# A change to a kernel

A Trainium2 kernel in Tile. Each change is traced through the code before it is run; then its result is given, and at the end why.

## The inputs

From the reference program:

~~~python
D_MODEL = 2048
BATCH = 1
SEQ = 512
DEPTH = 1
MIX_WIDTH = D_MODEL
DIFF_WIDTH = MIX_WIDTH // 2
MLA_WIDTH = MIX_WIDTH - DIFF_WIDTH
DH_DIFF = 64
DV_DIFF = 2 * DH_DIFF
H_DIFF = DIFF_WIDTH // DV_DIFF
QK_NOPE = 128
QK_ROPE = 64
QK_HEAD = QK_NOPE + QK_ROPE
V_MLA = 128
H_MLA = MLA_WIDTH // V_MLA
Q_LORA = 512
KV_LORA = 256
ROPE_THETA = 10000.0
D_FF = ((8 * D_MODEL + 3 * 256 - 1) // (3 * 256)) * 256
REL_BUCKETS = 32
REL_MAX_DIST = 128
Q_BLOCK = 128
EPS = 1e-6
Q_DIFF_COLS = H_DIFF * 2 * DH_DIFF
K_DIFF_COLS = H_DIFF * 2 * DH_DIFF
V_DIFF_COLS = H_DIFF * DV_DIFF
IN_COLS = Q_DIFF_COLS + K_DIFF_COLS + V_DIFF_COLS + Q_LORA + KV_LORA + QK_ROPE
kernel_name = "hybrid_diffattn_mla_adaln_encoder"
_drawn_inputs = setup_inputs
def setup_inputs(seed: int = 0) -> dict:
    key = jax.random.key(seed)
    ks = jax.random.split(key, 24)
    f32 = jnp.float32
    L = DEPTH
    def w(k, shape, fan_in, scale=1.0):
        return jax.random.normal(k, shape, f32) * (scale * fan_in ** -0.5)
    def gain(k, shape):
        return 1.0 + 0.02 * jax.random.normal(k, shape, f32)
    return {
        "x": jax.random.normal(ks[0], (BATCH, SEQ, D_MODEL), f32),
        "c": jax.random.normal(ks[1], (BATCH, D_MODEL), f32),
        "rel_bias": 0.5 * jax.random.normal(ks[2], (REL_BUCKETS, H_DIFF), f32),
        "w_ada": w(ks[3], (L, D_MODEL, 6 * D_MODEL), D_MODEL, 0.5),
        "b_ada": 0.1 * jax.random.normal(ks[4], (L, 6 * D_MODEL), f32),
        "g_norm1": gain(ks[5], (L, D_MODEL)),
        "w_in": w(ks[6], (L, D_MODEL, IN_COLS), D_MODEL),
        "g_q_diff": gain(ks[7], (L, DH_DIFF)),
        "g_k_diff": gain(ks[8], (L, DH_DIFF)),
        "lambda_vecs": 0.1 * jax.random.normal(ks[9], (L, 4, DH_DIFF), f32),
        "g_subln": gain(ks[10], (L, DV_DIFF)),
        "g_q_a": gain(ks[11], (L, Q_LORA)),
        "w_q_b": w(ks[12], (L, Q_LORA, H_MLA * QK_HEAD), Q_LORA),
        "g_kv_a": gain(ks[13], (L, KV_LORA)),
        "w_kv_b": w(ks[14], (L, KV_LORA, H_MLA * (QK_NOPE + V_MLA)), KV_LORA),
        "g_q_mla": gain(ks[15], (L, QK_HEAD)),
        "g_k_mla": gain(ks[16], (L, QK_HEAD)),
        "w_out": w(ks[17], (L, MIX_WIDTH, D_MODEL), MIX_WIDTH),
        "g_norm2": gain(ks[18], (L, D_MODEL)),
        "w_gate": w(ks[19], (L, D_MODEL, D_FF), D_MODEL),
        "w_up": w(ks[20], (L, D_MODEL, D_FF), D_MODEL),
        "w_down": w(ks[21], (L, D_FF, D_MODEL), D_FF),
    }
def setup_inputs(seed=0):
    import zlib
    import numpy as np
    out = dict(_drawn_inputs(seed))
    spreads = {}
    factors = {'rel_bias': 3.503,
     'g_norm1': 8.0,
     'g_q_diff': 8.0,
     'g_k_diff': 8.0,
     'lambda_vecs': 8.0,
     'g_subln': 24.239,
     'g_q_a': 8.0,
     'w_q_b': 3.462,
     'g_kv_a': 8.0,
     'g_q_mla': 8.0,
     'g_k_mla': 8.0,
     'g_norm2': 8.0}
    for name, (base, spread) in spreads.items():
        noise = np.random.default_rng([zlib.crc32(name.encode()), seed]).standard_normal(out[name].shape)
        drawn = base * np.exp(spread * noise) if base else spread * noise
        out[name] = __import__('jax').numpy.asarray(drawn.astype(out[name].dtype))
    for name, factor in factors.items():
        out[name] = (out[name] * factor).astype(out[name].dtype)
    return out
~~~

## The kernel

This version passes the check below. Parts that the changes do not touch are left out, as marked.

~~~python
import math
from contextlib import ExitStack, nullcontext
import numpy as np
import concourse.bass as bass
import concourse.tile as tile
from concourse import mybir
from concourse._compat import with_exitstack
F32 = mybir.dt.float32
F32R = mybir.dt.float32r
AF = mybir.ActivationFunctionType
ALU = mybir.AluOpType
AX = mybir.AxisListType
PSUM = bass.MemoryType.PSUM
DRAM = bass.MemoryType.DRAM
P = 128
D = 2048
S = 512
NT = S // P
KC = D // P
H = 8
DFF = 5632
QL = 512
KVL = 256
ROPE = 64
NOPE = 128
QKH = 192
EPS = 1e-6
LAMBDA_INIT = 0.8 - 0.6 * math.exp(-0.3 * 0)
ORDERED = {mybir.EngineType.PE}
N_SLOTS = 45
T2_BUFS = 4
FIRST = 5
MODULATE = ((0, 2, (0, 0), (0, 0)), (2, 2, (0.0, 13.0), (13.5, 20.0)), (4, 4, (14.0, 36.0), (36.5, 41.5)),
            (8, 4, (38.0, 72.0), (73.0, 82.0)), (12, 4, (74.0, 112.0), (113.0, 124.0)))
BLOCKS = ((0, 2), (2, 2), (4, 4), (8, 4), (12, 4))
PARTS = (2, 4, 4, 4, 4, 4)
STRAIGHT = 2
X_SLOTS = 24
W_BUFS = 3
AHEAD = 2
PRODUCTS = (("B11", 0, "X"), ("B21", 2, "Z"), ("T2", 5, "X"), ("T1", 4, "W"), ("T3", 1, "X"), ("T4", 3, "Y"),
            ("B22", 6, "W"))
class Weights:
    def __init__(self, nc, pool, plan):
        self.nc, self.pool, self.plan = nc, pool, plan
        self.raw, self.parts, self.at = {}, {}, 0
        self.flip, self.busy = 0, 0
    def tile(self, kind):
        if kind == "raw":
            return self.pool.tile([P, 1024], F32, tag="raw", bufs=3, name="raw")
        return self.pool.tile([P, 1024], F32R, tag=kind, bufs=2, name=kind)
    def load(self, i):
        if i >= len(self.plan) or i in self.raw or i in self.parts:
            return
        _, shape, srcs, _ = self.plan[i]
        n = int(np.prod(shape))
        raw = self.tile("raw")
        if len(srcs.shape) == 3:
            self.nc.sync.dma_start(out=raw[:, :n].rearrange("p (k n) -> p k n", k=shape[0]), in_=srcs)
        else:
            rv = raw[:, :n].rearrange("p (k s n) -> p k s n", k=shape[0], s=3)
            for k in range(shape[0]):
                self.nc.sync.dma_start(out=rv[:, k], in_=srcs[:, k])
        self.raw[i] = raw
    def split(self, i):
        if i >= len(self.plan) or i in self.parts:
            return
        self.load(i)
        nc = self.nc
        _, shape, _, eng = self.plan[i]
        n = int(np.prod(shape))
        raw = self.raw.pop(i)
        hi, lo = self.tile("hi"), self.tile("lo")
        nc.scalar.copy(out=hi[:, :n], in_=raw[:, :n])
        if eng == "pool" and self.busy > 0:
            self.busy -= 1
            eng = "dve"
        if eng == "alt":
            self.flip ^= 1
            eng = "dve" if self.flip else "pool"
        e = nc.vector if eng == "dve" else nc.gpsimd
        e.tensor_tensor(out=lo[:, :n], in0=raw[:, :n], in1=hi[:, :n].bitcast(F32), op=ALU.subtract)
        self.parts[i] = tuple(w[:, :n].rearrange("p (k n) -> p k n", k=shape[0]) for w in (hi, lo))
    def get(self, key):
        i = self.at
        assert self.plan[i][0] == key, (self.plan[i][0], key)
        self.at += 1
        self.split(i)
        self.load(i + 1)
        self.split(i + 1)
        self.load(i + 2)
        return self.parts.pop(i)
class Filler:
    def __init__(self, gen):
        self.gen, self.debt, self.done = gen, 0.0, False
    def run(self, us):
        self.debt += us
        while self.debt > 0 and not self.done:
            t = next(self.gen, None)
            if t is None:
                self.done = True
            elif t == 0:
                self.debt = 0
            else:
                self.debt -= t
    def until(self, cond):
        while not cond() and not self.done:
            if next(self.gen, None) is None:
                self.done = True
    def finish(self):
        self.until(lambda: False)
def weight_plan(a):
    w_in = a["w_in"][0]
    qkv = w_in[:, 0:3 * H * P].rearrange("(k p) (s n) -> p k s n", p=P, s=3)
    plan = []
    def rows(w, r0, nk, c0, n):
        return w[r0:r0 + nk * P, c0:c0 + n].rearrange("(k p) n -> p k n", p=P)
    def add_in(h, j):
        plan.append((("in", h, j), [2, 384], qkv[:, 2 * j:2 * j + 2, :, h * P:(h + 1) * P],
                     "dve" if h < FIRST else "pool"))
    for k0, nk in BLOCKS:
        for h in range(FIRST):
            for j in range(k0 // 2, (k0 + nk) // 2):
                add_in(h, j)
    for h in range(FIRST, H):
        for j in range(KC // 2):
            add_in(h, j)
    c0 = 3 * H * P
    for i in range(2):
        for j in range(KC // 4):
            plan.append((("cq", i, j), [4, 256], rows(w_in, j * 512, 4, c0 + i * 256, 256), "pool"))
    for j in range(KC // 2):
        plan.append((("ckv", j), [2, 320], rows(w_in, j * 256, 2, c0 + QL, 320), "pool"))
    def add_out(b, j0, j1):
        for j in range(j0, j1):
            plan.append((("out", b, j), [2, 512], rows(a["w_out"][0], j * 256, 2, b * 512, 512), OUT_SPLIT if j < 4 and b != 1 else "dve"))
    for pr in range(4):
        for j in range(2):
            plan.append((("qb", pr, j), [2, 384], rows(a["w_q_b"][0], j * 256, 2, pr * 384, 384), "pool"))
        plan.append((("kvb", pr), [2, 512], rows(a["w_kv_b"][0], 0, 2, pr * 512, 512), "pool"))
        if pr == 1:
            add_out(2, 0, 4)
        elif pr == 3:
            add_out(3, 0, 4)
    add_out(0, 0, 8)
    add_out(1, 0, 8)
    add_out(2, 4, 8)
    add_out(3, 4, 8)
    for j in range(STRAIGHT):
        for k4 in range(4):
            for n in ("gate", "up"):
                plan.append(((n, j, k4), [4, 256], rows(a["w_" + n][0], k4 * 512, 4, j * 256, 256), "dve"))
    return plan
def down_plan(a):
    plan, j = [], 0
    for n in PARTS:
        for b in range(4):
            for q in range(n):
                src = a["w_down"][0][(j + q) * 256:(j + q + 1) * 256, b * 512:(b + 1) * 512]
                plan.append((("down", b, j + q), [2, 512], src.rearrange("(k p) n -> p k n", p=P), "dve"))
        j += n
    return plan
@with_exitstack
def hybrid_layer(ctx, tc, a, out):
    nc = tc.nc
    act, dve, pool, pe, sp = nc.scalar, nc.vector, nc.gpsimd, nc.tensor, nc.sync
    w_ada = a["w_ada"][0].rearrange("(p q) n -> p q n", q=KC)
    b_ada = a["b_ada"]
    x = a["x"][0]
    const = ctx.enter_context(tc.tile_pool(name="const", bufs=1))
    psum = ctx.enter_context(tc.tile_pool(name="psum", bufs=4, space=PSUM))
    dram = ctx.enter_context(tc.tile_pool(name="dram", bufs=1, space=DRAM))
    def open_pool(name, side="left"):
        p = tc.tile_pool(name=name, bufs=1, reuse_waits="tile", side=side)
        return p, p.__enter__()
    def close_pool(p):
        p[0].__exit__(None, None, None)
    wp_pool, big_pool = open_pool("wp", "right"), open_pool("big", "right")
    wp, big = wp_pool[1], big_pool[1]
    W = Weights(nc, wp, weight_plan(a))
    def slot(name, dt=F32R):
        return big.tile([P, S], dt, tag="A", bufs=N_SLOTS, name=name)
    def bank(tag, name):
        return psum.tile([P, 512], F32, tag=tag, name=name)
    turn, spare = [0], ["tmp"]
    def next_tag():
        turn[0] ^= 1
        return "tmp" if turn[0] else "acc"
    def f(ap):
        return ap.bitcast(F32)
    def tsl(t):
        return slice(t * P, (t + 1) * P)
    def mm3(o, ah, al, bh, bl, start, stop):
        pe.matmul(o, ah, bh, start=start, stop=False)
        pe.matmul(o, al, bh, start=False, stop=False)
        pe.matmul(o, ah, bl, start=False, stop=stop)
    ident = const.tile([P, P], F32, name="ident")
    sp.dma_start(out=ident, in_=a["ident"])
    c_col = const.tile([P, KC], F32, name="c_col")
    sp.dma_start(out=c_col, in_=a["c"][0].rearrange("(p q) -> p q", q=KC))
    act.activation(c_col, c_col, AF.Silu)
    ones = const.tile([P, 1], F32, name="ones")
    dve.memset(ones, 1.0)
    ones_r = const.tile([P, P], F32R, name="ones_r")
    act.activation(ones_r, ident, AF.Identity, scale=0.0, bias=ones)
    mhalf = const.tile([P, 4 * NT], F32, name="mhalf")
    dve.memset(mhalf, -0.5)
    def rsqrt(dst, src, scale, eps=EPS):
        n = src.shape[-1]
        pool.tensor_scalar(out=dst, in0=src, scalar1=scale, scalar2=eps, op0=ALU.mult, op1=ALU.add)
        pool.tensor_tensor(out=dst, in0=dst, in1=mhalf[:, :n], op=ALU.pow)
    sh = open_pool("sh")
    st = open_pool("st")
    stage = st[1].tile([P, P], F32, name="stage")
    (C_G1, C_BSH1, C_BSC1, C_G2, C_BSH2, C_BSC2, C_SUB, C_GQ, C_GK, C_QM, C_KM, C_QA, C_KVA, N_SMALL) = (
        0, 16, 32, 48, 64, 80, 96, 97, 98, 99, 100, 101, 105, 107)
    small = const.tile([P, N_SMALL], F32, name="small")
    def rows(r, src, n):
        sp.dma_start(out=stage[r:r + n, :], in_=src.rearrange("(r n) -> r n", n=P))
    N_FIRST = 48
    rows(C_G1, a["g_norm1"][0], 16)
    rows(C_BSH1, b_ada[0, 0:2 * D], 32)
    def scol(c, n=1):
        return small[:, c:c + n]
    anti = const.tile([P, P], F32, name="anti")
    G1 = const.tile([P, KC], F32, name="G1")
    SH1 = const.tile([P, KC], F32, name="SH1")
    G2 = const.tile([P, KC], F32, name="G2")
    SH2 = const.tile([P, KC], F32, name="SH2")
    nlam = const.tile([P, 1], F32, name="nlam")
    vecd = dram.tile([H, 1024], F32, name="vecd")
    rowd = dram.tile([1, D], F32, name="rowd")
    x1d = dram.tile([S, D], F32, name="x1d")
    actd = dram.tile([DFF // P, P, S], F32, name="actd")
    def keep_busy(tag, n):
        ps = bank(tag, "ps_busy")
        for _ in range(n):
            pe.matmul(ps[:, :P], ones_r, ones_r, start=True, stop=True)
    def ada_sum(raws, accs, col0, width, nq, bias=None):
        acc = accs()
        if bias is not None:
            pool.memset(acc[:, :width], 0.0)
            sp.dma_start(out=acc[0:1, :width], in_=bias)
        for j in range(KC // nq):
            raw = raws()
            raw = raw[:, :nq * width].rearrange("p (q n) -> p q n", q=nq)
            sp.dma_start(out=raw, in_=w_ada[:, nq * j:nq * (j + 1), col0:col0 + width])
            for i in range(nq):
                q = nq * j + i
                if bias is None and q == 0:
                    dve.tensor_scalar(out=acc[:, :width], in0=raw[:, i, :width], scalar1=c_col[:, 0:1], scalar2=None,
                                      op0=ALU.mult)
# ... lines 253 to 257 left out
    def ada_sums(raws, accs, p_scale, p_shift, k0, nk, nq, sums):
        for part in (p_scale, p_shift):
            acc = None
            for acc in ada_sum(raws, accs, part * D + k0 * P, nk * P, nq):
                if acc is None:
                    yield None
            sums.append(acc)
# ... lines 265 to 282 left out
    def ada_columns(sums, k0, nk, G, SH, cg, cbs, cbh):
        ks = slice(k0, k0 + nk)
        ps = bank(spare[0], "ps_ada")
        for i, acc in enumerate(sums):
            for m in range(nk):
                pe.matmul(ps[:, i * nk + m:i * nk + m + 1], acc[:, tsl(m)], ones, start=True, stop=True)
        dve.tensor_tensor(out=G[:, ks], in0=ps[:, 0:nk], in1=scol(cbs + k0, nk), op=ALU.add)
        dve.tensor_tensor(out=G[:, ks], in0=G[:, ks], in1=scol(cg + k0, nk), op=ALU.mult)
        dve.tensor_tensor(out=SH[:, ks], in0=ps[:, nk:2 * nk], in1=scol(cbh + k0, nk), op=ALU.add)
    def ada_row(raws, accs, part, c0, width, nq, tag, emit):
# ... lines 293 to 301 left out
        ps = bank(tag or spare[0], "ps_row")
        pe.matmul(ps[:, :width], ones_r, ah[:, :width], start=True, stop=False)
        pe.matmul(ps[:, :width], ones_r, al[:, :width], start=False, stop=True)
        emit(ps[:, :width], c0, width)
        yield None
    def raws0():
        return st[1].tile([P, 1024], F32, tag="araw", bufs=5, name="araw")
    def accs0(dt=F32):
        return st[1].tile([P, 1024], dt, tag="acc", bufs=2, name="adaacc")
    ssq1 = st[1].tile([P, NT, 4], F32, name="ssq1")
    rstd1 = st[1].tile([P, NT], F32, name="rstd1")
# ... lines 313 to 316 left out
    def modulation_sums(k0, nk):
        yield from ada_pair(raws0, accs0, 1, 0, k0, nk, sums1[k0])
    def evacuate(kc, ps, both):
        xt, hh, hl = slot("xt", F32), slot("hh"), slot("hl")
        if both:
            last_hh[0] = act.activation(hh, ps, AF.Identity, scale=G1[:, kc:kc + 1], bias=SH1[:, kc:kc + 1]).ins
            dve.tensor_scalar(out=xt, in0=ps, scalar1=G1[:, kc:kc + 1], scalar2=SH1[:, kc:kc + 1], op0=ALU.mult,
                              op1=ALU.add)
        else:
            act.activation(xt, ps, AF.Identity, scale=G1[:, kc:kc + 1], bias=SH1[:, kc:kc + 1])
            last_hh[0] = act.copy(out=hh, in_=xt).ins
        dve.tensor_tensor(out=hl, in0=xt, in1=f(hh), op=ALU.subtract)
        hT[kc] = (hh, hl)
    def turned(kc):
        ps = bank(spare[0], "ps_x")
        for t in range(NT):
            pe.transpose(ps[:, tsl(t)], xs[t][kc // 4][:, tsl(kc % 4)], ident)
        return ps
    def modulation(k0, nk):
        for b in range(1, 4):
            if k0 <= 4 * b - 2 < k0 + nk:
                with tc.issue_after(last_hh[0]):
                    for t in range(NT):
                        act.activation(xs[t][b], xs[t][b], AF.Copy, scale=rstd1[:, t:t + 1])
        ada_columns(sums1[k0], k0, nk, G1, SH1, C_G1, C_BSC1, C_BSH1)
        yield None
        for kc in range(k0, k0 + nk):
            evacuate(kc, turned(kc), False)
            yield None
    for i in range(16):
# ... lines 347 to 352 left out
    stage2 = st[1].tile([P, P], F32, name="stage2")
    def load_small():
        def rows(r, src, n):
            act.dma_start(out=stage2[r - N_FIRST:r - N_FIRST + n, :], in_=src.rearrange("(r n) -> r n", n=P))
# ... lines 357 to 367 left out
    def use_small():
        n = N_SMALL - N_FIRST
        ps = bank(spare[0], "ps_small")
        pe.transpose(ps[:, :n], stage2[:n, :], ident[:n, :n])
        dve.tensor_copy(out=small[:, N_FIRST:], in_=ps[:, :n])
        for c, n, s1, op in ((C_BSC2, 16, 1.0, ALU.add), (C_SUB, 1, 1.0 - LAMBDA_INIT, ALU.mult),
                             (C_GQ, 1, 0.125, ALU.mult), (C_QM, 1, QKH ** -0.5, ALU.mult)):
            dve.tensor_scalar(out=scol(c, n), in0=scol(c, n), scalar1=s1, scalar2=None, op0=op)
    for t in range(NT):
        for b in range(4):
            sq = st[1].tile([P, 512], F32, tag="sq", bufs=2, name="sq1")
# ... lines 379 to 399 left out
    def raw_tile(name="raw_in"):
        return sh[1].tile([P, 384], F32, tag="rin", bufs=16, name=name)
    def project(pss, lhs, width, chunks, k0=0, n=None, first=True, last=True, fine=False):
        n = len(lhs) if n is None else n
        kc = k0
# ... lines 405 to 407 left out
            def mm(t, i):
                hh, hl = lhs[kc + i]
                mm3(pss[t][:, :width], hh[:, tsl(t)], hl[:, tsl(t)], wh[:, i], wl[:, i],
                    first and kc + i == k0, last and kc + i == k0 + n - 1)
# ... lines 412 to 426 left out
    raw_in = {}
    def head_block(h, k0, nk, tag, fine=False):
        pss = [bank(tag, "ps_in") for _ in range(NT)]
        yield from project(pss, hT, 384, [("in", h, j) for j in range(k0 // 2, (k0 + nk) // 2)], k0, nk,
                           fine=fine)
        if k0 == 0:
            raw_in[h] = [raw_tile() if h < 4 else slot("raw_s", F32)[:, :384] for _ in range(NT)]
        for t in range(NT):
            if k0 == 0:
                act.copy(out=raw_in[h][t], in_=pss[t][:, :384])
            else:
                dve.tensor_tensor(out=raw_in[h][t], in0=raw_in[h][t], in1=pss[t][:, :384], op=ALU.add)
    def block(key, chunks, width):
        pss = [bank("acc", "ps_in") for _ in range(NT)]
        yield from project(pss, hT, width, chunks, fine=True)
        while sum(k not in range(4, FIRST) for k in raw_in) >= 4:
            yield 0
        r = [raw_tile() for _ in range(NT)]
        for t in range(NT):
            act.copy(out=r[t][:, :width], in_=pss[t][:, :width])
        raw_in[key] = r
    def lambda_scale():
        le = const.tile([P, 2], F32, name="le")
        lp = slot("lp", F32)[:, :128].rearrange("p (a b) -> p a b", a=2)
        dve.tensor_tensor(out=lp, in0=lv[:, 0:4:2, :], in1=lv[:, 1:4:2, :], op=ALU.mult)
        dve.tensor_reduce(out=le, in_=lp, axis=AX.X, op=ALU.add)
        act.activation(le, le, AF.Exp)
        dve.tensor_tensor(out=nlam, in0=le[:, 1:2], in1=le[:, 0:1], op=ALU.subtract)
        dve.tensor_scalar(out=nlam, in0=nlam, scalar1=-LAMBDA_INIT, scalar2=None, op0=ALU.add)
    rb = st[1].tile([32, H], F32, name="rb")
    oh = st[1].tile([32, 1024], F32, name="oh")
    lv = st[1].tile([P, 4, 64], F32, name="lv")
    def load_bias():
        act.dma_start(out=rb, in_=a["rel_bias"])
        act.dma_start(out=oh, in_=a["onehot"])
        act.dma_start(out=lv, in_=a["lambda_vecs"].broadcast_to([P, 4, 64]))
    def bias_strips():
        for i in range(2):
            ps = bank(spare[0], "ps_vec")
            pe.matmul(ps[0:H, :], rb, oh[:, i * 512:(i + 1) * 512], start=True, stop=True)
            vec = slot("vec", F32)
            dve.tensor_copy(out=vec[0:H, :], in_=ps[0:H, :])
            sp.dma_start(out=vecd[:, i * 512:(i + 1) * 512], in_=vec[0:H, :])
    def paced(gen, n, span):
        return [gen, n, 0, span]
    def run(g, at):
        gen, n, done, (start, end) = g
        due = n * min(1.0, max(0.0, (at - start) / (end - start)))
        while g[2] < due:
            g[2] += 1
            next(gen, None)
    at = 0.0
# ... lines 479 to 502 left out
    wk = open_pool("wk")
    def t2(name):
        return wk[1].tile([P, S], F32R, tag="T2", bufs=T2_BUFS, name=name)
    def p2(name):
        return wk[1].tile([P, S], F32, tag="P", bufs=6, name=name)
    def sm(n, tag, bufs=4):
        return const.tile([P, n], F32, tag=tag, bufs=bufs, name=tag)
    def at2(name):
        return wk[1].tile([P, S], F32R, tag=name, bufs=2, name=name)
    def dup_tile(name):
        return sh[1].tile([P, 2, 2, 64], F32, tag="dup", bufs=8, name=name)
    def split_v(src, own=False):
        vv = (wk if own else sh)[1].tile([P, 2, P], F32R, tag="v", bufs=2 if own else 8, name="v")
        act.copy(out=vv[:, 0, :], in_=src)
        dve.tensor_tensor(out=vv[:, 1, :], in0=src, in1=f(vv)[:, 0, :], op=ALU.subtract)
        return vv
    def split_t(ps, hi, lo, gain=None, r=slice(0, P)):
        if gain is None:
            act.copy(out=hi, in_=ps)
            dve.tensor_tensor(out=lo, in0=ps[r], in1=f(hi)[r], op=ALU.subtract)
        else:
            act.activation(hi, ps, AF.Copy, scale=small[:, gain:gain + 1])
            dve.scalar_tensor_tensor(out=lo, in0=ps[r], scalar=small[r, gain:gain + 1], in1=f(hi)[r],
                                     op0=ALU.mult, op1=ALU.subtract)
        return hi, lo
    klo = [wk[1].tile([P, S], F32R, tag="klo", bufs=2, name="klo") for _ in range(2)]
    for kl in klo:
        act.activation(kl.rearrange("p (a b) -> p a b", b=P), ident.unsqueeze(1).broadcast_to([P, 4, P]), AF.Copy, scale=0.0)
    def stacked(srcs, kind, new, gain=None, perm=None, kl=None):
        ps = bank("tmp", "ps_" + kind)
        for t in range(NT):
            pe.transpose(ps[:, tsl(t)], srcs[t].rearrange("p a b -> p (a b)"), ident if perm is None else perm)
        hi = new(kind + "2")
        if kind == "q":
            return split_t(ps, hi, hi[64:128, :], gain, slice(64, 128))
        split_t(ps, hi, klo[kl][0:64, :], gain, slice(0, 64))
        return hi, klo[kl]
# ... lines 540 to 555 left out
    def diff_norm(h):
        raw = raw_in.pop(h)
        ssq = sm(NT * 4, "ssq", 2)
        rs = sm(NT * 4, "rs", 2)
        for t in range(NT):
            sq = wk[1].tile([P, 384], F32, tag="sq", bufs=2, name="sq")[:, :256]
# ... lines 562 to 577 left out
    def load_strip(h):
        strip = wk[1].tile([P, 896], F32, tag="strip", bufs=1, name="strip")
        sp.dma_start(out=strip, in_=bass.AP(vecd.tensor, vecd.offset + h * 1024, [[1, P], [1, 896]]))
        strips[h] = strip
    class DiffHead:
        def __init__(self, h):
            self.h = h
            self.qd, self.kd, self.v = diff_norm(h)
            W.busy = NORM_BUSY
            self.Q, self.K, self.st4, self.zT = [], [], {}, []
        def operands(self, c):
            self.Q.append(stacked([q[:, c] for q in self.qd], "q", t2, C_GQ, anti)[0])
            self.K.append(stacked([k[:, c] for k in self.kd], "k", t2, C_GK, kl=c))
        def scores(self, qt):
# ... lines 592 to 595 left out
            for c in range(2):
                ps = bank("tmp", "ps_s")
                pe.matmul(ps, self.Q[c][:, tsl(qt)], self.K[c][0], start=True, stop=False)
                pe.matmul(ps, self.Q[c][:, tsl(qt)], self.K[c][1], start=False, stop=True)
                pm = p2("pm")
                o = 384 - 128 * qt
# ... lines 602 to 616 left out
        def trans(self, qt):
            ps = bank("tmp", "ps_aT")
            for kt in range(NT):
                pe.transpose(ps[:, tsl(kt)], self.st4[qt][0][:, tsl(kt)], ident)
            self.st4[qt] += split_t(ps, at2("aTh"), at2("aTl"))
        def values(self, qt):
            _, cf, ah, al = self.st4.pop(qt)
            pz = bank("tmp", "ps_z")
            for kt in range(NT):
                pe.matmul(pz[:, 0:256], ah[:, tsl(kt)], self.v[kt].rearrange("p a b -> p (a b)"), start=(kt == 0),
                          stop=False)
            for kt in range(NT):
                pe.matmul(pz[:, 0:128], al[:, tsl(kt)], self.v[kt][:, 0, :], start=False, stop=(kt == NT - 1))
            zb = wk[1].tile([P, P], F32, tag="zb", bufs=1, name="zb")
            act.copy(out=zb, in_=pz[:, 128:256])
            z = wk[1].tile([P, P], F32, tag="z", bufs=4, name="z")
# ... lines 633 to 640 left out
        def finish(self):
            ps = bank("tmp", "ps_zT")
            for qt in range(NT):
                pe.transpose(ps[:, tsl(qt)], self.zT[qt], anti)
            mixT[self.h] = split_t(ps, slot("mh"), slot("ml"), C_SUB)
    epsq = const.tile([P, NT], F32, name="epsq")
    sskpe = const.tile([P, NT], F32, name="sskpe")
    kpe = sh[1].tile([P, NT, 64], F32, name="kpe")
    latT = {}
    def rope(dst, src, tb, t, nh):
        tmp = sh[1].tile([P, 2, 2, 32], F32, tag="rt", bufs=1, name="rt")
        s4 = src.rearrange("p h (s n) -> p h s n", s=2)
        o4 = dst.rearrange("p h (s n) -> p h s n", s=2)
        for i in range(2):
            pool.tensor_tensor(out=tmp[:, :nh, i, :], in0=s4[:, :, 1 - i, :],
                               in1=tb[1][:, t, i, :].unsqueeze(1).broadcast_to([P, nh, 32]), op=ALU.mult)
        pool.tensor_tensor(out=o4, in0=s4, in1=tb[0][:, t].unsqueeze(1).broadcast_to([P, nh, 2, 32]), op=ALU.mult)
        pool.tensor_tensor(out=o4, in0=o4, in1=tmp[:, :nh], op=ALU.add)
    def latents():
        cqa, cqb, ckv = raw_in.pop("cq0"), raw_in.pop("cq1"), raw_in.pop("ckv")
        def ssq(src, dst):
            sq = wk[1].tile([P, 384], F32, tag="sq", bufs=2, name="sq")[:, :256]
            act.activation(sq[:, :src.shape[-1]], src, AF.Square, accum_out=dst)
        def columns(name, src, gains):
            for k in range(2):
                ps = bank("acc", "ps_l")
                for t in range(NT):
                    pe.transpose(ps[:, tsl(t)], src[t][:, tsl(k)], ident)
                latT[name].append(split_t(ps, slot(name + "h"), slot(name + "l"), gains + k))
                yield 0.44
        rkv = sm(NT, "rkv", 1)
        part = sm(NT, "cqpart", 1)
        for t in range(NT):
            ssq(ckv[t][:, :KVL], rkv[:, t:t + 1])
        rsqrt(rkv, rkv, 1.0 / KVL)
        for t in range(NT):
            pool.tensor_tensor(out=ckv[t][:, :KVL], in0=ckv[t][:, :KVL], in1=rkv[:, t:t + 1].broadcast_to([P, KVL]),
                               op=ALU.mult)
        ktab = rotary("g_k_mla", slot("ktab", F32))
        latT["cq"], latT["ckv"] = [], []
        yield from columns("cq", cqa, C_QA)
        yield from columns("cq", cqb, C_QA + 2)
        yield 0
        yield from columns("ckv", ckv, C_KVA)
        for t in range(NT):
            ssq(cqa[t][:, :256], epsq[:, t:t + 1])
            ssq(cqb[t][:, :256], part[:, t:t + 1])
            ssq(ckv[t][:, KVL:KVL + ROPE], sskpe[:, t:t + 1])
            rope(kpe[:, t:t + 1, :], ckv[t][:, KVL:KVL + ROPE].unsqueeze(1), ktab, t, 1)
        pool.tensor_tensor(out=epsq, in0=epsq, in1=part, op=ALU.add)
        pool.tensor_scalar(out=epsq, in0=epsq, scalar1=EPS / QL, scalar2=EPS * EPS, op0=ALU.mult, op1=ALU.add)
    pairs = {}
    def copy(by_act, dst, src):
        if by_act:
            act.copy(out=dst, in_=src)
        else:
            dve.tensor_copy(out=dst, in_=src)
    def mla_project(pr):
        pss = [bank("acc", "ps_in") for _ in range(NT)]
        yield from project(pss, latT["cq"], 384, [("qb", pr, 0), ("qb", pr, 1)], fine=True)
        qn, qp = [], []
        rs = sm(2 * NT, "rsq", 3)
        for t in range(NT):
            q = raw_tile("qm")
            copy(Q_ACT[t], q, pss[t][:, :384])
            q = q.rearrange("p (h n) -> p h n", h=2)
            qn.append(q)
            d = dup_tile("qpe")
            rope(d[:, :, 0, :], q[:, :, NOPE:], qtab, t, 2)
            pool.tensor_copy(out=d[:, :, 1, :], in_=d[:, :, 0, :])
            qp.append(d)
        for t in range(NT):
            sq = wk[1].tile([P, 384], F32, tag="sq", bufs=2, name="sqm").rearrange("p (a b) -> p a b", a=2)
            act.activation(sq, qn[t], AF.Square)
            dve.tensor_reduce(out=rs[:, 2 * t:2 * t + 2], in_=sq, axis=AX.X, op=ALU.add)
        rs2 = rs.rearrange("p (t h) -> p t h", t=NT)
        pool.tensor_scalar(out=rs, in0=rs, scalar1=1.0 / QKH, scalar2=None, op0=ALU.mult)
        pool.tensor_tensor(out=rs2, in0=rs2, in1=epsq.unsqueeze(2).broadcast_to([P, NT, 2]), op=ALU.add)
        pool.tensor_tensor(out=rs, in0=rs, in1=mhalf[:, :2 * NT], op=ALU.pow)
        pss = [bank("acc", "ps_in") for _ in range(NT)]
        yield from project(pss, latT["ckv"], 512, [("kvb", pr)], fine=True)
        kn, kp, v = [], [], []
        rk = sm(2 * NT, "rsk", 2)
        for t in range(NT):
            pv = pss[t].rearrange("p (h s n) -> p h s n", h=2, s=2)
            sq = wk[1].tile([P, 384], F32, tag="sq", bufs=2, name="sqm")[:, :256].rearrange("p (a b) -> p a b", a=2)
            act.activation(sq, pv[:, :, 0, :], AF.Square)
            dve.tensor_reduce(out=rk[:, 2 * t:2 * t + 2], in_=sq, axis=AX.X, op=ALU.add)
            vr = sh[1].tile([P, 2, P], F32, tag="v", bufs=8, name="vr")
            act.copy(out=vr, in_=pv[:, :, 1, :])
            v.append(vr)
            k = raw_tile("kn")[:, :256].rearrange("p (h n) -> p h n", h=2)
            copy(K_ACT[t], k, pv[:, :, 0, :])
            kn.append(k)
        rk2 = rk.rearrange("p (t h) -> p t h", t=NT)
        pool.tensor_tensor(out=rk2, in0=rk2, in1=sskpe.unsqueeze(2).broadcast_to([P, NT, 2]), op=ALU.add)
        rsqrt(rk, rk, 1.0 / QKH)
        for t in range(NT):
            r = rk[:, 2 * t:2 * t + 2].unsqueeze(2)
            pool.tensor_tensor(out=kn[t], in0=kn[t], in1=r.broadcast_to([P, 2, P]), op=ALU.mult)
            d = dup_tile("kpt")
            pool.tensor_tensor(out=d, in0=kpe[:, t:t + 1, :].unsqueeze(1).broadcast_to([P, 2, 2, 64]),
                               in1=r.unsqueeze(3).broadcast_to([P, 2, 2, 64]), op=ALU.mult)
            kp.append(d)
        pairs[pr] = (qn, qp, kn, kp, v, rs)
    class MlaHead:
        def __init__(self, g):
            self.g, self.hh = g, g % 2
            self.qn, self.qp, self.kn, self.kp, self.v, self.rs = pairs[g // 2]
            self.P, self.vs, self.aT = [], [], []
        def operands(self, i):
            hh = self.hh
            if i < 2:
                srcs, gain, name = ((self.qn, C_QM, "qT"), (self.kn, C_KM, "kT"))[i]
                ps = bank("tmp", "ps_" + name)
                for t in range(NT):
                    pe.transpose(ps[:, tsl(t)], srcs[t][:, hh, :NOPE], ident)
                new = t2 if i else slot
                r = split_t(ps, new(name + "h"), new(name + "l"), gain)
                if i == 0:
                    self.qT = r
                else:
                    self.kT = r
            elif i == 2:
                self.qr, _ = stacked([q[:, hh] for q in self.qp], "q", slot)
            else:
                self.kr = stacked([k[:, hh] for k in self.kp], "k", slot, kl=hh)
        def scores(self, qt):
            qs = tsl(qt)
            ps = bank("tmp", "ps_s")
            mm3(ps, self.qT[0][:, qs], self.qT[1][:, qs], *self.kT, True, False)
            pe.matmul(ps, self.qr[:, qs], self.kr[0], start=False, stop=False)
            pe.matmul(ps, self.qr[:, qs], self.kr[1], start=False, stop=True)
            stt = sm(4, "st")
            dve.tensor_reduce(out=stt[:, 0:1], in_=ps, axis=AX.X, op=ALU.max, negate=True)
            pm = p2("pm")
            r = self.rs[:, 2 * qt + self.hh:2 * qt + self.hh + 1]
            dve.tensor_tensor(out=stt[:, 0:1], in0=stt[:, 0:1], in1=r, op=ALU.mult)
            act.activation(pm, ps, AF.Exp, scale=r, bias=stt[:, 0:1], accum_out=stt[:, 1:2])
            dve.reciprocal(out=stt[:, 2:3], in_=stt[:, 1:2])
            dve.tensor_scalar(out=pm, in0=pm, scalar1=stt[:, 2:3], scalar2=None, op0=ALU.mult)
            self.P.append(pm)
        def trans(self, kt):
            ps = bank("tmp", "ps_aT")
            for qt in range(NT):
                pe.transpose(ps[:, tsl(qt)], self.P[qt][:, tsl(kt)], ident)
            self.aT.append(split_t(ps, at2("aTh"), at2("aTl")))
            self.vs.append(split_v(self.v[kt][:, self.hh, :], True))
        def values(self, kt):
            if kt == 0:
                self.pz = bank("tmp", "ps_z")
            v = self.vs.pop(0)
            mm3(self.pz, v[:, 0, :], v[:, 1, :], *self.aT.pop(0), kt == 0, kt == NT - 1)
            if kt == NT - 1:
                mixT[H + self.g] = split_t(self.pz, slot("mh"), slot("ml"))
    def slot_of(dt=F32):
        return slot("ada", dt)
    def gate1():
        def emit(ps, c0, width):
            row = slot_of()
            dve.tensor_copy(out=row[0:1, :width], in_=ps[0:1, :])
            sp.dma_start(out=rowd[0:1, c0:c0 + width], in_=row[0:1, :width])
        for c0 in range(0, D, 512):
            yield from ada_row(slot_of, slot_of, 2, c0, 512, 1, "tmp", emit)
    def out_half(b):
        pss = [bank("acc", "ps_o") for _ in range(NT)]
        yield from project(pss, mixT, 512, [("out", b, j) for j in range(4)], 0, H, last=(b > 1), fine=True)
        if b > 1:
            half[b] = [slot("half", F32) for _ in range(NT)]
            for t in range(NT):
                act.copy(out=half[b][t], in_=pss[t])
        else:
            half[b] = pss
    def second_modulation(raws, accs, k0, k1, nq):
        for k in range(k0, k1, 4):
            sums = []
            yield from ada_sums(raws, accs, 4, 3, k, 4, nq, sums)
            for _ in range(6):
                yield None
            ada_columns(sums, k, 4, G2, SH2, C_G2, C_BSC2, C_BSH2)
            yield None
            G2_done[0] = k // 4 + 1
    def projections():
        for h in range(1, FIRST):
            yield from head_block(h, *BLOCKS[-1], "acc", True)
            ready.add(h)
        for h in range(FIRST, H):
            yield from block(h, [("in", h, j) for j in range(KC // 2)], 384)
            ready.add(h)
        for i in range(2):
            yield from block(f"cq{i}", [("cq", i, j) for j in range(KC // 4)], 256)
        yield from block("ckv", [("ckv", j) for j in range(KC // 2)], KVL + ROPE)
        yield from latents()
        for pr in range(4):
            yield from mla_project(pr)
            if pr in (1, 3):
                yield from out_half({1: 2, 3: 3}[pr])
            while pr not in started or mixT[H - 1] is None:
                yield 0
        yield from out_half(0)
    def side_work():
        if GATE_EARLY:
            yield from gate1()
        while 0 not in started:
            yield None
        if not GATE_EARLY:
            yield from gate1()
        yield from second_modulation(slot_of, slot_of, 0, MOD_EARLY, 1)
    half, G2_done = {}, [0]
    spare[0] = "tmp"
    ready, started = {0}, set()
    fill, side = Filler(projections()), side_work()
    def between(us, n):
        fill.run(us)
        for _ in range(n):
            next(side, None)
    diffs, heads = [DiffHead(0)], []
    load_strip(0)
    between(START_FILL, 0)
    for c in range(2):
        between(START_FILL, 0)
        diffs[0].operands(c)
    between(START_FILL, 0)
    qtab = rotary("g_q_mla", sh[1].tile([P, 512], F32, name="qtab"), QKH ** -0.5)
    for h in range(H):
        cur = diffs[h]
        for step in DIFF_STEPS.split():
            kind, i = step[0], int(step[1:] or 0)
            if kind == "F":
                between(DIFF_FILL[h] / DIFF_STEPS.count("F"), DIFF_SIDE[h])
            elif kind == "n":
                if h + 1 < H:
                    fill.until(lambda: h + 1 in ready)
                    diffs.append(DiffHead(h + 1))
            elif kind == "o":
                if h + 1 < H:
                    diffs[h + 1].operands(i)
                else:
                    if i == 0:
                        fill.until(lambda: 0 in pairs)
                        heads.append(MlaHead(0))
                    heads[0].operands(2 * i)
                    heads[0].operands(2 * i + 1)
            elif kind == "e":
                if h > 0:
                    diffs[h - 1].finish()
            else:
                {"s": cur.scores, "t": cur.trans, "v": cur.values}[kind](i)
    for g in range(H + 1):
        cur = heads[g] if g < H else None
        prev = heads[g - 1] if g > 0 else None
        if g % 2 == 0:
            started.add(g // 2)
        for step in MLA_STEPS.split():
            kind, i = step[0], int(step[1:] or 0)
            if kind == "F":
                if g < H:
                    between(MLA_FILL[g] / MLA_STEPS.count("F"), MLA_SIDE[i])
            elif kind == "o":
                if g < H - 1:
                    if i == 0:
                        fill.until(lambda: (g + 1) // 2 in pairs)
                        heads.append(MlaHead(g + 1))
                    heads[g + 1].operands(i)
            elif kind == "s":
                if cur:
                    cur.scores(i)
            elif kind == "e":
                if g == 0:
                    diffs[H - 1].finish()
            elif prev:
                (prev.trans if kind == "t" else prev.values)(i)
    for _ in side:
        pass
    fill.finish()
    close_pool(wk)
    close_pool(sh)
    fp = open_pool("fp")
    fo = open_pool("fo")
    ssq2 = fp[1].tile([P, NT, 4], F32, name="ssq2")
    rstd2 = fp[1].tile([P, NT], F32, name="rstd2")
    x1T = [None] * KC
    def xtile(name="x1", dt=F32):
        return fp[1].tile([P, 512], dt, tag="x1", bufs=X_SLOTS, name=name)
    x1 = [[xtile() for _ in range(4)] for _ in range(NT)]
    def tmp(name):
        return fo[1].tile([P, S], F32, tag="tmp", bufs=4, name=name)
    gt1 = fo[1].tile([P, D], F32, name="gt1")
    def residual(pss, b, t, gt):
        cs = slice(b * 512, (b + 1) * 512)
        tm = tmp("tm")
        dve.tensor_tensor(out=tm, in0=pss[t], in1=gt[:, cs], op=ALU.mult)
        return dve.tensor_tensor(out=x1[t][b], in0=x1[t][b], in1=tm, op=ALU.add).ins
    def transposes(b, tag):
        pss = [bank(tag, "ps_xT") for _ in range(4)]
        for t in range(NT):
            for k in range(4):
                pe.transpose(pss[k][:, tsl(t)], x1[t][b][:, tsl(k)], ident)
        for k in range(4):
            s = xtile("x1T")
            act.copy(out=s, in_=pss[k])
            x1T[b * 4 + k] = s
    def accs2(dt=F32):
        return xtile("adaacc", dt)
    mod2 = second_modulation(xtile, accs2, MOD_EARLY, KC, 1)
    turn[0] = 1
# ... lines 947 to 992 left out
    comb = [hp[1].tile([P, 7, 2, 256], F32R, tag="comb", bufs=8, name="comb") for _ in range(8)]
    s3 = sx[1].tile([P, 8, 256], F32, name="s3")
    def h2(kc, part):
        i = kc // 8 * 2
        return comb[kc % 8][:, i:i + 2, part, :]
    def half_rows(ap):
        return ap.rearrange("p (a b) -> p a b", a=2)
    def second_norm(k0):
        while G2_done[0] <= k0 // 4:
            next(mod2, None)
        for kc in range(k0, k0 + 4):
            xt = x1T[kc]
            dve.scalar_tensor_tensor(out=xt, in0=xt, scalar=G2[:, kc:kc + 1], in1=rB, op0=ALU.mult, op1=ALU.mult)
            act.activation(h2(kc, 0), half_rows(xt), AF.Identity, bias=SH2[:, kc:kc + 1])
            dve.scalar_tensor_tensor(out=h2(kc, 1), in0=half_rows(xt), scalar=SH2[:, kc:kc + 1], in1=f(h2(kc, 0)),
                                     op0=ALU.add, op1=ALU.subtract)
    shs = fp[1].tile([P, 8], F32, name="shs")
# ... lines 1010 to 1023 left out
    def shift_sums():
        dve.tensor_tensor(out=shs, in0=SH2[:, 0:8], in1=SH2[:, 8:16], op=ALU.add)
    def gate_up(j, between):
# ... lines 1027 to 1041 left out
        sg = wp.tile([P, 1024], F32, tag="raw", bufs=3, name="sg").rearrange("p (m s) -> p m s", m=2)
# ... lines 1043 to 1046 left out
    N_UNITS = 2 * (DFF // 256 - STRAIGHT)
    LAST_Q = 7 * N_UNITS
    units, split = {}, {}
    fw = []
    def load_half(u, kh):
        if u >= N_UNITS:
            return
        j, n = divmod(u, 2)
        j += STRAIGHT
        src = a["w_gate" if n == 0 else "w_up"][0][kh * 1024:(kh + 1) * 1024, j * 256:(j + 1) * 256]
        t = fw[0][1].tile([P, 8, 256], F32, tag="wr", bufs=3, name="wr")
        sp.dma_start(out=t, in_=src.rearrange("(k p) n -> p k n", p=P))
        for n in range(2):
            units.setdefault(u, {})[f"B{kh + 1}{n + 1}"] = t[:, :, tsl(n)]
    def minus(out, x, y):
        dve.tensor_tensor(out=out, in0=x, in1=y, op=ALU.subtract)
    def prepare(q):
# ... lines 1064 to 1068 left out
        if i == 0:
            w["T1"], w["T2"] = [wp.tile([P, 1024], F32, tag="lo", bufs=2, name="wt").rearrange(
# ... lines 1071 to 1075 left out
        hi, lo = [fw[0][1].tile([P, 8, P], F32R, tag=n, bufs=W_BUFS, name=n) for n in ("wh", "wl")]
# ... lines 1077 to 1083 left out
    def multiply(q, ps):
# ... lines 1085 to 1090 left out
        for k in range(8):
            c = comb[k][:, ci]
            pe.matmul(ps[bk], wh[:, k], c[:, 0], start=first and k == 0, stop=False, skip_group_check=True)
            pe.matmul(ps[bk], wh[:, k], c[:, 1], start=False, stop=False, skip_group_check=True)
            pe.matmul(ps[bk], wl[:, k], c[:, 0], start=False, stop=k == 7, skip_group_check=True)
        return ps[bk]
    def unit(u):
        ps = {}
        cu = wp.tile([P, 1024], F32, tag="hi", bufs=2, name="cu").rearrange("p (c s) -> p c s", c=4)
        def plus(i, j, b):
            dve.tensor_tensor(out=cu[:, i], in0=cu[:, j], in1=b, op=ALU.add)
        for i in range(7):
# ... lines 1103 to 1107 left out
            if i == 0:
                act.copy(out=cu[:, 0], in_=b)
            elif i == 1:
                plus(0, 0, b)
            elif i == 2:
                act.copy(out=cu[:, 2], in_=b)
            elif i == 4:
                act.copy(out=cu[:, 1], in_=b)
                plus(3, 1, ps["W"])
                load_half(u + 1, 1)
            elif i == 5:
                plus(1, 1, b)
            elif i == 6:
                plus(2, 2, b)
            if u == N_UNITS - 1 and i in LATE:
                LATE[i]()
        return cu
    class DownWeights(Weights):
        def tile(self, kind):
            if kind == "raw":
                t = fw[0][1].tile([P, 8, 256], F32, tag="wr", bufs=3, name="raw")
            else:
                t = fw[0][1].tile([P, 8, P], F32R, tag="w" + kind[0], bufs=W_BUFS, name=kind)
            return t.rearrange("p a b -> p (a b)")
    Wd = DownWeights(nc, None, down_plan(a))
    acts = {}
    def load_acts(i):
        j0 = sum(PARTS[:i])
        r = acts[i] = []
        for kt in range(2 * j0, 2 * (j0 + PARTS[i])):
            if i == 0:
                both = wp.tile([P, 1024], F32R, tag=("raw", "lo")[kt % 2], bufs=(3, 2)[kt % 2], name="act0")
                ah, al = both[:, :512], both[:, 512:]
                if kt % 4 == 0:
                    avs = fw[0][1].tile([P, 8, 256], F32, tag="wr", bufs=3, name="av0").rearrange(
                        "p (k a) b -> p k (a b)", k=4)
                av = avs[:, kt % 4]
            else:
                ah, al = [fd[1].tile([P, S], F32R, tag="ax", bufs=32, name="ax") for _ in range(2)]
                av = fd[1].tile([P, S], F32, tag="x1r", bufs=4, name="av")
# ... lines 1148 to 1160 left out
        close_pool(fp)
        fw.append(open_pool("fw"))
        load_half(0, 0)
        load_half(0, 1)
        yield
        prepare(0)
        yield
        for q in range(1, AHEAD):
            prepare(q)
        yield
    gate_up(0, iter(()))
    for j in range(1, STRAIGHT):
        mid = between() if j == STRAIGHT - 1 else iter(())
        gate_up(j, mid)
    for _ in mid:
        pass
    tags = ("acc", "tmp") if turn[0] else ("tmp", "acc")
    for p in range(8):
        act.copy(out=comb[p][:, 1, 0, :], in_=s3[:, p])
        minus(comb[p][:, 1, 1, :], s3[:, p], f(comb[p][:, 1, 0, :]))
    close_pool(sx)
    LATE = {4: lambda: list(load_acts(0))}
    for u in range(N_UNITS):
        res = unit(u)
        if u % 2 == 0:
            g = res
            act.activation(g, g, AF.Silu)
        else:
            ao = wp.tile([P, 1024], F32, tag="raw", bufs=3, name="ao").rearrange("p (c s) -> p c s", c=4)
            dve.tensor_tensor(out=ao, in0=g, in1=res, op=ALU.mult)
            j = u // 2 + STRAIGHT
            sp.dma_start(out=actd[2 * j:2 * j + 2].rearrange("f p s -> p f s"),
                         in_=ao.rearrange("p (f c) s -> p f (c s)", f=2))
    turn[0] = 1 if tags[(N_UNITS - 1) % 2] == "tmp" else 0
    close_pool(hp)
    fd = open_pool("fd", "right")
    sums = [[fd[1].tile([P, 512], F32, tag="sums", bufs=16, name="sums") for _ in range(4)] for _ in range(NT)]
    gt2 = fd[1].tile([P, D], F32, name="gt2")
    pads = []
    def gate2():
        def raws():
            return wp.tile([P, 1024], F32, tag="raw", bufs=3, name="araw")
        turns = iter(("hi", "lo", "lo") * 4)
        def accs(dt=F32):
            t = next(turns)
            return wp.tile([P, 1024], dt, tag=t, bufs=2, name="adaacc")
        def emit(ps, c0, width):
            dve.tensor_copy(out=gt2[:, c0:c0 + width], in_=ps)
        for c0 in range(0, D, 512):
            yield from ada_row(raws, accs, 5, c0, 512, 2, None, emit)
    side = gate2()
    more = load_acts(1)
    next(more)
    pads.append(fd[1].tile([P, 8], F32, name="pad"))
    W = Wd
    n_parts = len(PARTS)
    j = 0
    for i, n in enumerate(PARTS):
        for b in range(4):
            tag = next_tag()
            spare[0] = "tmp" if tag == "acc" else "acc"
            pss = [bank(tag, "ps_d") for _ in range(NT)]
            cs = slice(b * 512, (b + 1) * 512)
            if b == 0 and 0 < i < n_parts - 1:
                more = load_acts(i + 1)
            if i == n_parts - 2:
                xr = []
                for t in range(NT):
                    xr.append(fd[1].tile([P, S], F32, tag="x1r", bufs=4, name="x1r"))
                    sp.dma_start(out=xr[t], in_=x1d[t * P:(t + 1) * P, cs])
            for step, _ in enumerate(project(pss, acts[i], 512, [("down", b, j + q) for q in range(n)])):
                if i == 0 or b > 0 and step % 2 == 0:
                    next(more, None)
                if 0 < i < n_parts - 2 and step % 2:
                    next(side, None)
            for t in range(NT):
                s = sums[t][b]
                if i == 0:
                    act.copy(out=s, in_=pss[t])
                elif i < n_parts - 1:
                    dve.tensor_tensor(out=s, in0=s, in1=pss[t], op=ALU.add)
                    if i == n_parts - 2:
                        dve.tensor_tensor(out=s, in0=s, in1=gt2[:, cs], op=ALU.mult)
                        dve.tensor_tensor(out=s, in0=s, in1=xr[t], op=ALU.add)
                else:
                    tm = fd[1].tile([P, S], F32, tag="x1r", bufs=4, name="tm")
                    dve.tensor_tensor(out=tm, in0=pss[t], in1=gt2[:, cs], op=ALU.mult)
                    dve.tensor_tensor(out=s, in0=s, in1=tm, op=ALU.add)
                    sp.dma_start(out=out[0, t * P:(t + 1) * P, cs], in_=s)
        if i == n_parts - 3:
            for _ in side:
                pass
        j += n
    close_pool(fd)
    close_pool(fw[0])
    close_pool(wp_pool)
NORM_BUSY = 8
OUT_SPLIT = "alt"
Q_ACT = (0, 0, 1, 1)
K_ACT = (0, 0, 0, 0)
GATE_EARLY = True
START_FILL = 5.2
DIFF_STEPS = "s0 F s1 n F t0 F e s2 v0 F t1 F s3 v1 F t2 F o0 v2 t3 F o1 v3 F"
DIFF_FILL = (26.0, 26.0, 26.0, 26.0, 26.0, 26.0, 26.0, 26.3)
DIFF_SIDE = (1, 2, 1, 2, 1, 2, 1, 1)
MLA_SIDE = (1, 2)
MOD_EARLY = 8
MOD_PACE = (2.0, 2.4, 2.7, 1.5)
MLA_STEPS = "s0 F t0 e F1 t1 s1 v0 F t2 F1 v1 t3 s2 F v2 F1 o0 v3 F o2 o3 s3 o1 F1"
MLA_FILL = (16.0, 15.7, 16.0, 0.2, 14.1, 19.0, 3.3, 12.8)
_INS = ["x", "c", "rel_bias", "w_ada", "b_ada", "g_norm1", "w_in", "g_q_diff", "g_k_diff", "lambda_vecs", "g_subln",
        "g_q_a", "w_q_b", "g_kv_a", "w_kv_b", "g_q_mla", "g_k_mla", "w_out", "g_norm2", "w_gate", "w_up", "w_down"]
def _constants():
    rel = np.arange(1024) - 511
    n = np.abs(rel)
    bucket = np.zeros(1024, np.int64)
    for i, first in enumerate((1, 2, 3, 4, 5, 6, 7, 8, 12, 16, 23, 32, 46, 64, 91)):
        bucket[n >= first] = i + 1
    bucket[rel > 0] += 16
    onehot = (np.arange(32)[:, None] == bucket[None, :]).astype(np.float32)
    inv = np.float32(1.0) / np.float32(10000.0) ** (np.arange(0, ROPE, 2, dtype=np.float32) / np.float32(ROPE))
    inv[[5, 27]] = np.nextafter(inv[[5, 27]], np.float32(0))
    ang = (np.arange(S, dtype=np.float32)[:, None] * inv[None, :]).astype(np.float64)
    rope = np.concatenate([np.cos(ang), np.sin(ang)], axis=1).astype(np.float32)
    return {"ident": np.eye(P, dtype=np.float32), "anti": np.eye(P, dtype=np.float32)[::-1].copy(), "onehot": onehot, "rope": rope}
def kernel(**inputs):
    import concourse.bacc as _bacc
    from concourse.bass_utils import run_bass_kernel_spmd as _run
    nc = _bacc.Bacc("TRN2", target_bir_lowering=False, num_devices=1)
    arrays, aps = {}, {}
    given = {n: np.ascontiguousarray(inputs[n]) for n in _INS}
    given.update(_constants())
    for name, v in given.items():
        arrays[f"in_{name}_dram"] = v
        aps[name] = nc.dram_tensor(f"in_{name}_dram", v.shape, mybir.dt.from_np(v.dtype), kind="ExternalInput").ap()
    out = nc.dram_tensor("out_0_dram", (1, S, D), F32, kind="ExternalOutput").ap()
    with tile.TileContext(nc) as tc:
        with tc.manual_schedule(engines=ORDERED):
            hybrid_layer(tc, aps, out)
    r = _run(nc, [arrays], core_ids=[0])
    return r.results[0]["out_0_dram"]
~~~

## The check

Each version is built for the chip and then run in the instruction-level simulator with its race detector on. The run must end, and the outputs must be finite and agree with the reference within bounds. A version can fail by a data race, a semaphore race, a deadlock, NaN or inf, wrong values, a read of memory that it has not written, or a refusal by the build. The simulator fills memory that was never written with NaN and refuses most reads of bytes that still belong to an earlier tile. Tile gives a tile its slot at its first write; tiles of one tag take their slots in the order in which the code first writes them, while other ready work may be reordered; a deadlock over slots is found when the kernel is built.

## Change 1, to the kernel above

~~~diff
--- before.py
+++ after.py
@@ -140,7 +140,7 @@
         plan.append((("kvb", pr), [2, 512], rows(a["w_kv_b"][0], 0, 2, pr * 512, 512), "pool"))
         if pr == 1:
             add_out(2, 0, 4)
-        elif pr == 3:
+        elif pr == 2:
             add_out(3, 0, 4)
     add_out(0, 0, 8)
     add_out(1, 0, 8)
@@ -833,8 +833,8 @@
         yield from latents()
         for pr in range(4):
             yield from mla_project(pr)
-            if pr in (1, 3):
-                yield from out_half({1: 2, 3: 3}[pr])
+            if pr in (1, 2):
+                yield from out_half(pr + 1)
             while pr not in started or mixT[H - 1] is None:
                 yield 0
         yield from out_half(0)
@@ -1267,7 +1267,7 @@
 MOD_EARLY = 8
 MOD_PACE = (2.0, 2.4, 2.7, 1.5)
 MLA_STEPS = "s0 F t0 e F1 t1 s1 v0 F t2 F1 v1 t3 s2 F v2 F1 o0 v3 F o2 o3 s3 o1 F1"
-MLA_FILL = (16.0, 15.7, 16.0, 0.2, 14.1, 19.0, 3.3, 12.8)
+MLA_FILL = (13.0, 12.5, 12.5, 12.5, 15.0, 15.0, 10.0, 10.5)
 _INS = ["x", "c", "rel_bias", "w_ada", "b_ada", "g_norm1", "w_in", "g_q_diff", "g_k_diff", "lambda_vecs", "g_subln",
         "g_q_a", "w_q_b", "g_kv_a", "w_kv_b", "g_q_mla", "g_k_mla", "w_out", "g_norm2", "w_gate", "w_up", "w_down"]
 def _constants():
~~~

### Trace

1. The diff, hunk by hunk.
   - `weight_plan`: `add_out(3, 0, 4)` moves from after pair 3's chunks to after pair 2's. It touches plan order and the tags raw, hi and lo.
   - `projections`: `out_half(3)` now follows `mla_project(2)`. It touches four acc banks and four `half` tiles of tag A.
   - `MLA_FILL`: eight new budgets, which move where filler work falls among the MLA steps.

2. Does the plan still match the consumer? `get` asserts `self.plan[i][0] == key`. The new plan is qb0, kvb0, qb1, kvb1, out2, qb2, kvb2, out3, qb3, kvb3, out0. The generator asks for pr 0, pr 1, `out_half(2)`, pr 2, `out_half(3)`, pr 3, `out_half(0)`. `pr + 1` gives 2 and 3, so keys and [2, 512] shapes match.

3. Are the mixT inputs of `out_half(3)` written? It reads kc 0..7. The loop after pr 0 yields 0 while `mixT[H - 1] is None`, and that entry is set by step `e` of g = 0. All eight exist in program order.

4. Are the half tiles intact later? `half[2]` and `half[3]` are written by `act.copy(out=half[b][t], in_=pss[t])` as before. `half[3]` is only written earlier, so its life in tag A grows.

5. Tag A has `N_SLOTS = 45`. Long-lived users in the MLA phase:
   - mixT of the differential heads: 8 x 2 = 16, kept because `add_out(0, 0, 8)` and block 1 still read them.
   - mixT of each finished MLA head: 2, from `values(3)` of the next g.
   - latT: cq has four (h, l) pairs and ckv two, so 12, read by every `mla_project` up to pr 3.
   - each `half[b]`: 4.
   - each MLA head: qT high and low, `qr`, and the high part of `kr`, so 4, read until its `s3`. kT uses tag T2.

6. When can pair 3's projection start? After pr 2 the generator loops on `while pr not in started`, and 2 is added at g = 4. Before its first matmul, `out_half(3)` has been emitted, including four copies that free the acc banks. `mla_project(3)` then takes `[bank("acc", "ps_in") for _ in range(NT)]`, with only four acc banks.

7. Tally at the start of g = 4, if `out_half(3)` is already done: 16 + 6 (heads 0, 1, 2) + 12 + 8 + 4 (head 4) = 46. That exceeds 45 by one before any modulation tile.

8. Does the new pacing avoid this? Estimated at 2.4 GHz, a pair's projection is 48 matmuls of 384 columns and 24 of 512, about 12.8 us. An out half is 96 of 512 columns, about 20.5 us. Work through `out_half(3)` is 66.6 us. `MLA_STEPS` has eight F; the first of g = 0 is lost to `yield 0`. Budget to the end of g = 4 is about 11.4 + 37.5 + 15 = 63.9 us, so the half copies fall early in g = 5. There the tally is 16 + 8 (heads 0 to 3) + 12 + 8 + 4 (head 5) = 48. The estimate fixes only the place; both places exceed 45.

9. Could something release a slot in time? At g = 5, 44 slots are taken before `half[3]`, so one half tile fits and three copies wait, keeping three acc banks. Possible releases are:
   - latT, after pair 3's matmuls, which need those acc banks.
   - head 5's four tiles, after `s3` of g = 5. Pair 3 is forced before that by `fill.until(lambda: (g + 1) // 2 in pairs)` at `o0`, and `o0` precedes `s3`.
   - mixT and half tiles, only by later output work.

   TensorE is in `ORDERED`, so its stream stays in code order and `s3` cannot pass the waiting matmul. The cycle is acc bank, half copy, A slot, latT or head 5, TensorE order, acc bank.

10. Would an earlier copy help? If the halves land in g = 3, the other claimants, head 4's operands or head 2's mixT, run short. The 46 tiles of step 7 must coexist before pair 3 can run, and head 4's scores stand before its release. Freedom on ScalarE and VectorE does not help, since no independent release exists.

11. Does the same count break the old order? There `half[3]` came after pair 3's last latT matmul. At the g = 4 operands the tally without it is 16 + 8 + 12 + 4 + 8 = 48 with all latT live. With cq released by the roughly 10.6 us of fill before `o0` it is 40, plus a few modulation tiles. A brief excess in g = 3 (46) only delays the late `kr` copy, which head 3's `s3` can release through a free tmp bank. This resolves the difference: the old excess had an independent release.

12. Left-out lines of `project` and `ada_sum` could alter pacing or add slots, but not remove live tiles. PSUM use stays four acc and four tmp banks. No new operand kind appears.

13. Forecast: the slot cycle of step 9 exists on every placement of `out_half(3)` before pair 3, and would be found when slots are assigned, ahead of any numerical result.

Verdict before the run: it deadlocks (chance of passing: 7 in 100).

### Result

The version deadlocked.

~~~text
DeadlockException: Deadlock detected!
Tile v_8050 (needed by I-8051, InstTensorCopy from kernel.py::516) is waiting for a slot of tag 'v' (without tag= or offset=, a tile's tag is its name) of pool 'wk' (bufs=2); all of that tag's slots are held by v_7961, v_8009.
Tile hi_7982 (needed by I-7984, InstTensorCopy from kernel.py::74) is waiting for a slot of tag 'hi' (without tag= or offset=, a tile's tag is its name) of pool 'wp' (bufs=2); all of that tag's slots are held by hi_7806, hi_7865.
Tile qTl_7849 (needed by I-7851, InstTensorScalarPtr from kernel.py::525) is waiting for a slot of tag 'A' of pool 'big' (bufs=45); all of that tag's slots are held by ada_7375, ada_7836, ckvh_5909, ckvh_5918, ckvl_5910, ckvl_5919, cqh_5820, cqh_5829, cqh_5838, cqh_5847, cql_5821, cql_5830, cql_5839, cql_5848, half_7199, half_7200, half_7201, half_7202, k2_7615, mh_2866, mh_3402, mh_3939, mh_4495, mh_5084, mh_5629, mh_6247, mh_6446, mh_6939, mh_7195, mh_7592, ml_2867, ml_3403, ml_3940, ml_4496, ml_5085, ml_5630, ml_6248, ml_6447, ml_6940, ml_7196, ml_7593, q2_7607, qTh_7585, qTh_7848, qTl_7586 [cut]
Tile ps_s_7896 (needed by I-7897, InstMatmult from kernel.py::194) is waiting for a slot of tag 'tmp' of pool 'psum' (bufs=4); all of that tag's slots are held by ps_k_7888, ps_qT_7843, ps_q_7880, ps_z_7735.
Tile raw_8192 (needed by I-8193, InstDMACopy from kernel.py::59) is waiting for a slot of tag 'raw' (without tag= or offset=, a tile's tag is its name) of pool 'wp' (bufs=3); all of that tag's slots are held by raw_7869, raw_7986, raw_8066.
If the tiles on a line above must be live at the same time, raise bufs= for their tag or give some of them another tag.
  line 1297, in kernel: with tile.TileContext(nc) as tc:
~~~

## Trying a fix

The fault shows before step 9's place. Tag A's line, cut after 45 names, lists 22 mixT tiles, 12 latT, four `half` (block 2), head 4's four (`qTh_7585`, `qTl_7586`, `q2_7607`, `k2_7615`), two `ada` and `qTh_7848`. That is 45, and head 5's `qTl_7849` waits at `o0` of g = 4. The change puts `out_half(3)` before `mla_project(3)`, so the eight cq tiles are still live, while head 4 is released only by later `s3` on ordered TensorE, behind `ps_s_7896` and full tmp banks. A repair must issue pair 3's query projection before head 5's operands and spare four more A slots for `half[3]`. Passing block 3 through the idle `strip` tile to DRAM does the second without the SBUF that a larger `N_SLOTS` needs.

~~~diff
--- before.py
+++ after.py
@@ -233,4 +233,5 @@
     x1d = dram.tile([S, D], F32, name="x1d")
     actd = dram.tile([DFF // P, P, S], F32, name="actd")
+    halfd = dram.tile([S, 512], F32, name="halfd")
     def keep_busy(tag, n):
         ps = bank(tag, "ps_busy")
@@ -699,4 +700,6 @@
         pss = [bank("acc", "ps_in") for _ in range(NT)]
         yield from project(pss, latT["cq"], 384, [("qb", pr, 0), ("qb", pr, 1)], fine=True)
+        if pr == 3:
+            latT.pop("cq")
         qn, qp = [], []
         rs = sm(2 * NT, "rsq", 3)
@@ -806,5 +809,10 @@
         pss = [bank("acc", "ps_o") for _ in range(NT)]
         yield from project(pss, mixT, 512, [("out", b, j) for j in range(4)], 0, H, last=(b > 1), fine=True)
-        if b > 1:
+        if b == 3:
+            for t in range(NT):
+                s = wk[1].tile([P, 896], F32, tag="strip", bufs=1, name="strip")
+                act.copy(out=s[:, :512], in_=pss[t])
+                sp.dma_start(out=halfd[t * P:(t + 1) * P, :], in_=s[:, :512])
+        elif b > 1:
             half[b] = [slot("half", F32) for _ in range(NT)]
             for t in range(NT):
@@ -901,4 +909,6 @@
                     if i == 0:
                         fill.until(lambda: (g + 1) // 2 in pairs)
+                        if g == 4:
+                            fill.until(lambda: "cq" not in latT)
                         heads.append(MlaHead(g + 1))
                     heads[g + 1].operands(i)
@@ -914,4 +924,7 @@
         pass
     fill.finish()
+    half[3] = [slot("half", F32) for _ in range(NT)]
+    for t in range(NT):
+        sp.dma_start(out=half[3][t], in_=halfd[t * P:(t + 1) * P, :])
     close_pool(wk)
     close_pool(sh)
~~~

Before head 5's operands, TensorE now finishes `out_half(3)` and pair 3's query matmuls, so eight cq slots come free: 34 held plus a few `ada` tiles and head 5's four stay below 45. The spill drains the acc banks through `strip` without tag A, and the reload makes 32 mixT plus eight half tiles, 40. Remaining risks are another tag's slots during the burst at g = 4, and left-out lines that use `half` or `strip` unexpectedly. Chance of passing: 77 in 100.

The patched version passed the check.

The run confirms that the patch cures the fault; it was not run on a chip. Block 3 stays ahead of pair 3, at the price of DRAM traffic, serial copies through one `strip` tile and less freedom in the g = 4 fill. No hunk was tested alone, so the need for both measures is unproven. "A repair must issue" is too strong: with enough further `A` slots, neither measure would be required. "Behind `ps_s_7896`" is inexact: that tile is the score bank of head 4's `s3` itself, and it waits for a tmp bank.

## Why change 1 failed

The rule is that a tile takes its slot at its first write, in code order within a tag; it comes from the check's text. A slot is given back only after the tile's last access, here head 4's `s3` on ordered TensorE. The four tmp banks in front of it are emptied into further `A` tiles, so the cycle is slot, `s3`, tmp bank, slot.

Before the change, g = 4's fill could run pair 3's cq matmuls ahead of `o0`, which freed eight tiles in time.

On a chip. The build stops while the instructions are being ordered, so no program exists and nothing reaches a chip.

The trace in hindsight. The forecast was right, but the cycle named was wrong. Steps 5 and 6 supplied the sound part: latT outlives the moved half.

Step 9, "The cycle is acc bank, half copy, A slot": no `half` tile or acc bank waits in the message; the tmp banks close the cycle.

Step 9, "At g = 5, 44 slots are taken before `half[3]`": the count leaves out the `ada` tiles, and the run never gets that far. All 45 are taken already at g = 4, with only four `half` tiles live.

Step 13, "the slot cycle of step 9 exists on every placement": the reported cycle does not contain `half[3]`. The patched version keeps `out_half(3)` before pair 3 and passes, with that block's tiles kept out of tag A until the filler work is finished.

Step 11's own 48 without `half[3]`, plus the two `ada` tiles held, gives a demand of at least 50, but was applied only to the old order. The pacing in steps 8 and 11 rested on left-out `project` lines. The message shows two `ada` tiles held at the deadlock.

To carry over. When filler work is moved ahead of the last reader of long-lived tiles, tally the tag at each later operand build, side-work tiles included, and check whether the instruction that frees slots needs a PSUM bank whose emptying needs those same slots.
